# A change to a kernel

A Trainium2 kernel in Tile. Each change is traced through the code before it is run; then its result is given, and at the end why.

## The inputs

From the reference program:

~~~python
D_MODEL = 1024
BATCH = 1
SEQ = 256
DEPTH = 4
N_MEM = 256
HEAD_DIM = 64
N_MIX_HEADS = 12
MIX_WIDTH = N_MIX_HEADS * HEAD_DIM
N_MEM_HEADS = 4
MEM_WIDTH = N_MEM_HEADS * HEAD_DIM
D_FF = 2816
CHUNK = 128
BLOCK_Q = 128
ROPE_THETA = 10000.0
DILATED_GROUPS = ((128, 1), (512, 4), (2048, 16))
HEADS_PER_DIL_GROUP = N_MIX_HEADS // len(DILATED_GROUPS)
DIL_OUT_WIDTH = HEADS_PER_DIL_GROUP * HEAD_DIM
RMS_EPS = 1e-6
LN_EPS = 1e-5
NEG_INF = -1e30
ATTN_SCALE = HEAD_DIM ** -0.5
MAX_POS_OFFSET = 1024
N_NORMS = 6
N_A = (DEPTH + 2) // 3
N_B = (DEPTH + 1) // 3
N_C = DEPTH // 3
A_IN = 2 * MIX_WIDTH + MEM_WIDTH
A_OUT = MIX_WIDTH + MEM_WIDTH
B_IN = 3 * MIX_WIDTH + MEM_WIDTH
B_OUT = DIL_OUT_WIDTH + MEM_WIDTH
C_IN = 3 * MIX_WIDTH + N_MIX_HEADS + MEM_WIDTH
C_OUT = MIX_WIDTH + MEM_WIDTH
kernel_name = 'hybrid_interleaved_gmlp_dilated_fox_macaron'
_drawn_inputs = setup_inputs
def setup_inputs(seed: int = 0) -> dict:
    key = jax.random.key(seed)
    ks = jax.random.split(key, 20)
    f32 = jnp.float32
    def dense(k, shape, fan_in):
        return jax.random.normal(k, shape, f32) * fan_in ** -0.5
    def gain(k, shape):
        return 1.0 + 0.02 * jax.random.normal(k, shape, f32)
    x = jax.random.normal(ks[0], (BATCH, SEQ, D_MODEL), f32)
    mem = jax.random.normal(ks[1], (BATCH, N_MEM, D_MODEL), f32)
    offset = jax.random.randint(ks[2], (BATCH, 1), 0, MAX_POS_OFFSET, dtype=jnp.int32)
    positions = (offset + jnp.arange(SEQ, dtype=jnp.int32)[None, :]).astype(jnp.int32)
    return {
        'x': x,
        'mem': mem,
        'positions': positions,
        'norm_g': gain(ks[3], (DEPTH, N_NORMS, D_MODEL)),
        'mem_norm_g': gain(ks[4], (DEPTH, D_MODEL)),
        'w_mem_kv': dense(ks[5], (DEPTH, D_MODEL, 2 * MEM_WIDTH), D_MODEL),
        'ffn_w_gate_up': dense(ks[6], (DEPTH, 2, D_MODEL, 2 * D_FF), D_MODEL),
        'ffn_w_down': dense(ks[7], (DEPTH, 2, D_FF, D_MODEL), D_FF),
        'a_w_in': dense(ks[8], (N_A, D_MODEL, A_IN), D_MODEL),
        'a_spatial_w': dense(ks[9], (N_A, N_MIX_HEADS, CHUNK, CHUNK), CHUNK),
        'a_spatial_b': gain(ks[10], (N_A, N_MIX_HEADS, CHUNK)),
        'a_v_norm_g': gain(ks[11], (N_A, MIX_WIDTH)),
        'a_w_out': dense(ks[12], (N_A, A_OUT, D_MODEL), A_OUT),
        'b_w_in': dense(ks[13], (N_B, D_MODEL, B_IN), D_MODEL),
        'b_w_out': dense(ks[14], (N_B, B_OUT, D_MODEL), B_OUT),
        'c_w_in': dense(ks[15], (N_C, D_MODEL, C_IN), D_MODEL),
        'c_forget_bias': jax.random.uniform(ks[16], (N_C, N_MIX_HEADS), f32, 1.0, 5.0),
        'c_w_out': dense(ks[17], (N_C, C_OUT, D_MODEL), C_OUT),
    }
def setup_inputs(seed=0):
    import zlib
    import numpy as np
    out = dict(_drawn_inputs(seed))
    spreads = {}
    factors = {'mem_norm_g': 7.029, 'a_spatial_b': 3.575, 'a_v_norm_g': 5.807}
    for name, (base, spread) in spreads.items():
        noise = np.random.default_rng([zlib.crc32(name.encode()), seed]).standard_normal(out[name].shape)
        drawn = base * np.exp(spread * noise) if base else spread * noise
        out[name] = __import__('jax').numpy.asarray(drawn.astype(out[name].dtype))
    for name, factor in factors.items():
        out[name] = (out[name] * factor).astype(out[name].dtype)
    return out
~~~

## The kernel

This version passes the check below. Parts that the changes do not touch are left out, as marked.

~~~python
from collections import deque
from contextlib import ExitStack
import numpy as np
import concourse.bass as bass
import concourse.tile as tile
from concourse import mybir
from concourse._compat import with_exitstack
F32 = mybir.dt.float32
F32R = mybir.dt.float32r
I32 = mybir.dt.int32
BF16 = mybir.dt.bfloat16
AF = mybir.ActivationFunctionType
ALU = mybir.AluOpType
AX = mybir.AxisListType
P = 128
SEQ = 256
D = 1024
KD = D // P
DFF = 2816
NF = DFF // P
DEPTH = 4
NH = 12
HD = 64
MIX = NH * HD
MEMW = 256
EPS = 1e-6
# ... lines 27 to 32 left out
def pairs(*cols):
    return tuple((c, c + P) for c in cols)
MIX_GROUPS = {
    0: [((768, 1280),), ((1280, 1536),)],
    1: [pairs(0, 256, 512, 768), pairs(1024, 1280, 128, 384), ((1536, 2048),), ((2048, 2304),),
        pairs(640, 896, 1152, 1408)],
    2: [((1536, 2048),), ((2048, 2316),)],
}
# ... lines 41 to 47 stand in the diff
    order = [("g0", l, f, i) for i in range(4)] + [("u0", l, f, i) for i in range(4)]
    nd = 0
    for j in range(GRP, NF):
        order += [("G", l, f, j), ("U", l, f, j)]
        if j >= 7 and nd < NF - HELD:
            order.append(("D", l, f, nd))
            nd += 1
    while nd < NF:
        order.append(("D", l, f, nd))
        nd += 1
    return order
def group_units(width):
    per = 1024 // width
    k = 0
    while k < KD:
        n = min(per, KD - k)
        yield k, n
        k += n
def group_width(rng):
    return sum(b - a for a, b in rng)
# ... lines 68 to 94 left out
def pack_weights(i):
    w_in = {0: i["a_w_in"][0], 1: i["b_w_in"][0], 2: i["c_w_in"][0], 3: i["a_w_in"][1]}
    w_out = {0: i["a_w_out"][0], 1: i["b_w_out"][0], 2: i["c_w_out"][0], 3: i["a_w_out"][1]}
    def rows(w, k, n):
# ... lines 99 to 107 left out
        elif c in ("G", "U"):
# ... lines 109 to 128 left out
def constants():
# ... lines 130 to 132 left out
    tri1 = np.concatenate([(s <= t), np.ones((P, P), bool)], axis=1).astype(np.float32)
# ... lines 134 to 143 left out
class Trunk:
    def __init__(self, ctx, tc, io):
        self.ctx, self.tc, self.nc, self.io = ctx, tc, tc.nc, io
# ... lines 147 to 149 left out
        self.main = pool("main")
        self.small = pool("small", 4)
        self.ps = pool("ps", space=bass.MemoryType.PSUM)
# ... lines 153 to 163 left out
        self.bg = deque()
    def rot(self, *shape):
        t = self.ps.tile([P, 512], F32, tag="rot", name="rot", bufs=4)
        return t
    def acc(self):
        return self.ps.tile([P, 1024], F32, tag="acc", name="acc", bufs=2)
# ... lines 170 to 187 left out
    def pump(self, lag=1, most=2):
        while most and self.split_n < len(self.plan) and self.split_n < self.released + RING - lag:
            self.split_next()
            most -= 1
    def split(self, hi, lo, src):
        self.nc.scalar.activation(out=hi, in_=src, func=AF.Copy)
        self.nc.vector.tensor_tensor(out=lo, in0=src, in1=hi.bitcast(F32), op=ALU.subtract)
    def take(self, *key):
        assert self.plan[self.taken] == key, (self.plan[self.taken], key)
        while not self.ready:
            self.split_next()
        a, b = unit_shape(key)
        self.taken += 1
        return tuple(t[:, :a * b].rearrange("p (a b) -> p a b", a=a) for t in self.ready.popleft())
    def slot(self, free=0):
        self.released += free
        if self.bg:
            self.bg.popleft()()
        self.pump()
# ... lines 207 to 214 left out
    def rows_chunk(self, out, x, k, t, w, kk, start, stop):
        lh = tuple(v[:, k, t * P:(t + 1) * P] for v in x)
        self.mm3(out, lh, tuple(v[:, kk, :] for v in w), start, stop)
    def cols_unit(self, out, x, w):
        for k in range(KD):
            self.mm3(out, tuple(v[:, k, :] for v in w), tuple(v[:, k, :] for v in x), k == 0, k == KD - 1)
    def rsqrt(self, out, ss, eps_tile):
        g = self.nc.gpsimd
        g.tensor_tensor(out=out, in0=ss, in1=eps_tile, op=ALU.add)
        g.tensor_tensor(out=out, in0=out, in1=self.neghalf, op=ALU.pow)
    def gain(self, l, n, tag):
        t = self.main.tile([P, D], F32, tag=tag, name=tag)
        self.nc.sync.dma_start(out=t, in_=self.io["norm_g"][l, n].partition_broadcast(P))
        return t
    def ln_stages(self, st, t, ps, post_scale, post_eps, gpost, gpre):
# ... lines 230 to 232 left out
        junk = lambda: self.main.tile([P, D], BF16, tag="junk", name="junk")
        ss = self.small.tile([P, 1], F32, tag="ss", name="ss")
# ... lines 235 to 238 left out
        def rows():
            if st["rows"] is None:
                st["rows"] = self.main.tile([P, 2, D], F32, tag="rows", name="rows")
# ... lines 242 to 259 left out
    def transpose_rows(self, rows, xt, t, n=KD):
        nc = self.nc
        for k0 in range(0, n, 4):
            ps = self.rot()
            for k in range(k0, k0 + 4):
                nc.tensor.transpose(ps[:, (k - k0) * P:(k - k0 + 1) * P], rows[:, k * P:(k + 1) * P], self.ident)
            src = ps.rearrange("p (k t) -> p k t", k=4)
            self.split(xt[0][:, k0:k0 + 4, t * P:(t + 1) * P], xt[1][:, k0:k0 + 4, t * P:(t + 1) * P], src)
    def new_xt(self, a="xth", b="xtl"):
        return tuple(self.main.tile([P, KD, SEQ], F32R, tag=n, name=n) for n in (a, b))
    def boundary(self, ys, post, pre):
        st = {}
        gpost = None if post is None else post[0]
        scale, eps = (None, None) if post is None else post[1:]
# ... lines 274 to 287 stand in the diff
        self.x = [c.tile([P, D], F32, name=f"x{t}") for t in range(2)]
        self.ident = c.tile([P, P], F32, name="ident")
        nc.sync.dma_start(out=self.x[0], in_=io["x"][:P, :])
        self.gpre = self.gain(0, 0, "gpre")
        nc.sync.dma_start(out=self.ident, in_=io["ident"])
        self.load_next()
        nc.sync.dma_start(out=self.x[1], in_=io["x"][P:, :])
        for _ in range(RAW - 1):
            self.load_next()
        self.neghalf = c.tile([P, 1], F32, name="neghalf")
        self.eps1 = c.tile([P, 1], F32, name="eps1")
        self.eps16 = c.tile([P, 1], F32, name="eps16")
        nc.gpsimd.memset(self.neghalf, -0.5)
# ... lines 301 to 308 stand in the diff
        self.tri1 = c.tile([P, SEQ], F32, name="tri1")
        self.mg = c.tile([P, DEPTH * KD], F32, name="mg")
        self.R = c.tile([P, SEQ], F32, name="R")
        self.r_mem = c.tile([P, 2], F32, name="r_mem")
# ... lines 313 to 331 stand in the diff
                d = fp.tile([P, SEQ], F32, tag="memf", name="memf", bufs=2)
                nc.vector.tensor_scalar(out=d[:, :P], in0=self.ident, scalar1=self.r_mem[:, t:t + 1], scalar2=None,
# ... lines 334 to 340 stand in the diff
        self.sin = c.tile([P, 2, HD], F32, name="sin")
        H = HD // 2
        pi = fp.tile([P, 2], I32, name="pi")
        pf = fp.tile([P, 2], F32, name="pf")
        inv = fp.tile([P, H], F32, name="inv")
        a, b, kt = (fp.tile([P, 2, H], F32, name=n) for n in ("ra0", "rb0", "rk0"))
# ... lines 347 to 379 left out
    def ffn(self, l, f, post_next, pre_next, last=False):
        nc, tc = self.nc, self.tc
        with tc.tile_pool(name=f"ffn{l}{f}", bufs=1, reuse_waits="tile") as fp:
# ... lines 383 to 386 left out
            def group0(t):
# ... lines 388 to 396 left out
                nc.vector.scalar_tensor_tensor(out=T, in0=T, scalar=1.0, in1=g, op0=ALU.add, op1=ALU.mult)
                u = self.rot()
                if t == 0:
                    held.extend(self.take("u0", l, f, i) for i in range(4))
                for i in range(4):
                    for kk in range(2):
                        k = 2 * i + kk
                        self.rows_chunk(u, xt, k, t, held[4 + i], kk, k == 0, k == 7)
                    self.slot(t)
                nc.vector.tensor_tensor(out=T, in0=T, in1=u, op=ALU.mult)
# ... lines 407 to 419 stand in the diff
            ys = [None, None]
            def hT(j, t):
                if j < GRP:
                    return tuple(h[:, j, t * P:(t + 1) * P] for h in h0)
                return tuple(h[:, t * P:(t + 1) * P] for h in hs[j])
# ... lines 425 to 433 left out
            for j in range(GRP, NF):
# ... lines 435 to 445 left out
                if j == GRP:
                    group0_t(1)
                    ys = [self.acc() for _ in range(2)]
                if j >= 7 and nd < NF - HELD:
                    w = self.take("D", l, f, nd)
                    for t in range(2):
                        down(nd, t, w)
                    nd += 1
                    self.slot(1)
            held = [self.take("D", l, f, j) for j in range(nd, NF)]
# ... lines 456 to 463 stand in the diff
            turn(1)
        if last:
            for t in range(2):
                nc.sync.dma_start(out=self.io["out"][t * P:(t + 1) * P, :], in_=self.x[t])
    def mem_chunk(self, k):
        m = self.main.tile([P, SEQ], F32, tag="memraw", name="memraw", bufs=2)
        self.nc.sync.dma_start(out=m, in_=self.io["mem_t"][k * P:(k + 1) * P, :])
        return m
# ... lines 472 to 481 left out
    def mem_kv(self, l):
        nc = self.nc
        km = self.main.tile([P, 2, SEQ], F32, tag="km", name="km")
        vm = self.main.tile([P, 2, SEQ], F32, tag="vm", name="vm")
        ps = self.rot().rearrange("p (a b) -> p a b", a=2)
# ... lines 487 to 490 left out
        ps = self.rot().rearrange("p (a b) -> p a b", a=2)
# ... lines 492 to 503 left out
    def rows_pass(self, held, t, xt):
        n, units = held
        ps = self.rot()
        for k, m, w in units:
            for kk in range(m):
                self.rows_chunk(ps[:, :n], xt, k + kk, t, w, kk, k + kk == 0, k + kk == KD - 1)
            self.slot(t)
        return ps
    def in_rows(self, l, g, xt):
        n = group_width(MIX_GROUPS[l % 3][g])
        ps = [self.rot() for _ in range(2)]
        for k, m in group_units(n):
            w = self.take("R", l, g, k, m)
            for t in range(2):
                for kk in range(m):
# ... lines 519 to 530 stand in the diff
        self.nc.scalar.activation(out=qm, in_=ps, func=AF.Copy, scale=-0.125)
        return qm
    def weigh(self, p, mn, den):
        nc = self.nc
        nc.scalar.activation(out=p, in_=p, func=AF.Exp, scale=-1.0, bias=mn, accum_out=den)
        rd = self.small.tile([P, 1], F32, tag="rd", name="rd")
        nc.vector.reciprocal(out=rd, in_=den)
        nc.vector.tensor_scalar(out=p, in0=p, scalar1=rd, scalar2=None, op0=ALU.mult)
# ... lines 539 to 550 left out
    def pair_steps(self, mp, blk, q, k, v, i, vcol, yt, soft, o, tiles, last):
        nc = self.nc
        def step(t):
# ... lines 554 to 576 left out
    def mem_steps(self, mp, qm, km, vm, yt, blk):
        nc = self.nc
        ops = {}
        def soft(p, sp, i, t, w):
            mn = self.small.tile([P, 2], F32, tag="mn", name="mn")
            nc.vector.tensor_reduce(out=mn, in_=sp[:, :, :SEQ], axis=AX.X, op=ALU.min)
            den = self.small.tile([P, 2], F32, tag="md", name="md")
            rd = self.small.tile([P, 2], F32, tag="mrd", name="mrd")
            for e in range(2):
                nc.scalar.activation(out=p[:, e, :], in_=sp[:, e, :SEQ], func=AF.Exp, scale=-1.0, bias=mn[:, e:e + 1],
                                     accum_out=den[:, e:e + 1])
            nc.vector.reciprocal(out=rd, in_=den)
            for e in range(2):
                nc.vector.tensor_scalar(out=p[:, e, :], in0=p[:, e, :], scalar1=rd[:, e:e + 1], scalar2=None, op0=ALU.mult)
        def o(i, t):
            if i == 0:
                ops[t] = self.rot()[:, :2 * P].rearrange("p (a b) -> p a b", a=2)
            return ops[t][:, i, :]
        def last(i, t):
            if i == 1:
# ... lines 597 to 617 stand in the diff
        w = o["w"][j]
        a = tuple(v[:, j, t * P:(t + 1) * P] for v in o["yt"])
        for x, y in ((a[0], w[0]), (a[0], w[1]), (a[1], w[0])):
            for h in range(2):
                self.nc.tensor.matmul(o["y"][t][:, h * 512:(h + 1) * 512], x, y[:, 0, h * 512:(h + 1) * 512],
# ... lines 623 to 635 stand in the diff
        with self.tc.tile_pool(name=f"mix{l}", bufs=1, reuse_waits="tile") as mp:
            getattr(self, "mix_" + kind)(mp, l, j, self.xt)
    def gains(self, l):
        return self.gain(l, 3, "gpost"), self.gain(l, 4, "gpre")
    def mix_a(self, mp, l, j, xt):
        nc, io = self.nc, self.io
        sw = mp.tile([P, NH, P], F32, name="sw")
        nc.sync.dma_start(out=sw, in_=io["sw"][j])
        bt = mp.tile([P, 6, P], F32, name="bt")
        for e in range(2):
            nc.sync.dma_start(out=bt[e * HD:(e + 1) * HD], in_=io["sb"][j, e].partition_broadcast(HD))
        vg = mp.tile([P, MIX], F32, name="vg")
        nc.sync.dma_start(out=vg, in_=io["vg"][j].partition_broadcast(P))
        vr = mp.tile([P, 2, MIX], F32, name="vr")
        ut = mp.tile([P, 6, SEQ], F32, name="ut")
# ... lines 651 to 657 stand in the diff
        def norm(t):
            bs = self.small.tile([P, 3, 6], F32, tag="bs", name="bs", bufs=2)
            for i in range(3):
                nc.vector.bn_stats(out=bs[:, i, :], in_=vr[:, t, i * 256:(i + 1) * 256])
            mv = self.small.tile([P, 2], F32, tag="mv", name="mv", bufs=2)
            nc.vector.bn_aggr(out=mv, in_=bs)
            r = self.small.tile([P, 1], F32, tag="vr", name="vr_", bufs=2)
            nc.vector.tensor_scalar(out=r, in0=mv[:, 1:2], scalar1=4.0, scalar2=16 * LN_EPS, op0=ALU.mult, op1=ALU.add)
# ... lines 666 to 678 stand in the diff
        a = self.rows_pass(held[0], 1, xt)
        b = self.rows_pass(held[1], 1, xt)
# ... lines 681 to 693 stand in the diff
            for pr in range(2):
                for c in range(2):
                    for e in range(2):
                        h = 4 * i + 2 * pr + e
                        nc.tensor.matmul(m[e * HD:(e + 1) * HD, pr, c, :], vr[:, c, h * HD:(h + 1) * HD], sw[:, h, :],
                                         start=True, stop=True)
            g = mp.tile([P, 2, 2, P], F32, tag="z2", name="g", bufs=2)
            nc.vector.tensor_tensor(out=g, in0=m, in1=bt[:, 2 * i:2 * i + 2, :].unsqueeze(2).to_broadcast([P, 2, 2, P]),
                                    op=ALU.add)
            gf = g.rearrange("p h c d -> p (h c d)")
# ... lines 704 to 718 stand in the diff
        nc.sync.dma_start(out=mask, in_=self.io["mask_b"])
        qk = mp.tile([P, 12, SEQ], F32, name="qk")
        vr = mp.tile([P, 2, MIX], F32, name="vr")
        H = HD // 2
        def rope(ps, t):
            a = mp.tile([P, 512], F32, tag="p", name="ra", bufs=4)
            b = mp.tile([P, 512], F32, tag="p", name="rb", bufs=4)
            p3, a3, b3 = (v.rearrange("p (h d) -> p h d", d=HD) for v in (ps, a, b))
            nc.vector.tensor_tensor(out=a3, in0=p3, in1=self.cos[:, t, :].unsqueeze(1).to_broadcast([P, 8, HD]), op=ALU.mult)
            for lo, hi in ((0, H), (H, HD)):
                nc.vector.tensor_tensor(out=b3[:, :, lo:hi], in0=p3[:, :, H - lo:HD - lo],
                                        in1=self.sin[:, t, lo:hi].unsqueeze(1).to_broadcast([P, 8, H]), op=ALU.mult)
            nc.vector.tensor_tensor(out=a, in0=a, in1=b, op=ALU.add)
            return a
        def turn(c0, nq, a, t):
            ps = self.rot().rearrange("p (k c) -> p k c", k=4)
            for k in range(4):
                nc.tensor.transpose(ps[:, k, :], a[:, k * P:(k + 1) * P], self.ident)
            for c, d, f in ((0, nq, -0.125), (nq, 4, 1.0)):
                if d > c:
                    nc.scalar.activation(out=qk[:, c0 + c:c0 + d, t * P:(t + 1) * P], in_=ps[:, c:d, :], func=AF.Copy,
                                         scale=f)
        def turn1(a, t):
            ps = self.rot().rearrange("p (k c) -> p k c", k=4)
            for k in range(4):
                nc.tensor.transpose(ps[:, k, :], a[:, k * P:(k + 1) * P], self.ident)
            for c, d, f in ((0, 2, 1.0), (2, 4, -0.125)):
                nc.scalar.activation(out=qk[:, 4 + c:4 + d, t * P:(t + 1) * P], in_=ps[:, c:d, :], func=AF.Copy, scale=f)
        h0 = self.take_rows(l, 0)
        r0 = rope(self.rows_pass(h0, 0, xt), 0)
# ... lines 749 to 755 stand in the diff
        r0 = rope(self.rows_pass(h0, 1, xt), 1)
        r1 = rope(self.rows_pass(h1, 1, xt), 1)
        ps = self.in_rows(l, 2, xt)
        turn(0, 3, r0, 1)
# ... lines 760 to 769 stand in the diff
            w = nk * P
            c0 = 0 if sp == 0 else 6
            def qi(g):
                return (0, 1, 2, 6, 7, 8)[3 * sp + g]
# ... lines 774 to 789 left out
            def T():
                s["pt"] = []
                for e in range(2):
                    pt = mp.tile([P, 6, P], F32, tag="pt", name="bpt", bufs=2)
                    self.turn_probs([s["p"][e][:, g, b * P:(b + 1) * P] for g in range(3) for b in range(nk)], pt)
                    s["pt"].append(pt)
            def V():
                o = self.rot()[:, :P]
                for b in range(3 * nk):
                    for e in range(2):
                        c = (4 * (b // nk) + 2 * sp + e) * HD
                        nc.tensor.matmul(o[e * HD:(e + 1) * HD], vr[:, b % nk, c:c + HD], s["pt"][e][:, b, :],
# ... lines 802 to 823 stand in the diff
        nc.sync.dma_start(out=mask, in_=self.io["mask_c"])
        fb = mp.tile([P, NH], F32, name="fb")
        nc.sync.dma_start(out=fb, in_=self.io["fbias"][j].partition_broadcast(P))
        qT = mp.tile([P, 6, SEQ], F32, name="qT")
        kT = mp.tile([P, 6, SEQ], F32, name="kT")
        vr = mp.tile([P, 2, MIX], F32, name="vr")
        lf = mp.tile([P, 2, NH], F32, name="lf")
        ta = mp.tile([P, 2, NH], F32, name="ta")
        ct = mp.tile([NH, SEQ], F32, name="ct")
        cr = mp.tile([P, 2, NH], F32, name="cr")
        cb = mp.tile([P, NH, SEQ], F32, name="cb")
        def evac(ps, t):
            nc.scalar.activation(out=vr[:, t, 0:512], in_=ps[0], func=AF.Copy)
            nc.vector.tensor_tensor(out=lf[:, t, :], in0=ps[1][:, 256:268], in1=fb, op=ALU.add)
            nc.scalar.activation(out=vr[:, t, 512:768], in_=ps[1][:, 0:256], func=AF.Copy)
        h0 = self.take_rows(l, 0)
        a = self.rows_pass(h0, 0, xt)
# ... lines 841 to 847 stand in the diff
        nc.scalar.activation(out=ta, in_=lf, func=AF.Abs)
        nc.scalar.activation(out=ta, in_=ta, func=AF.Exp, scale=-1.0)
        nc.scalar.activation(out=ta, in_=ta, func=AF.Ln, bias=1.0)
        nc.vector.scalar_tensor_tensor(out=lf, in0=lf, scalar=0.0, in1=ta, op0=ALU.min, op1=ALU.subtract)
        def sums():
            tri, ones = self.tri1[:, :P], self.tri1[:, P:]
            a = self.rot()
            nc.tensor.matmul(a[:NH, :SEQ], lf[:, 0, :], self.tri1, start=True, stop=False)
            nc.tensor.matmul(a[:NH, P:SEQ], lf[:, 1, :], tri, start=False, stop=True)
            nc.scalar.activation(out=ct, in_=a[:NH, :SEQ], func=AF.Copy)
            b = self.rot()
            nc.tensor.matmul(b[:, 0:NH], tri, lf[:, 0, :], start=True, stop=True)
            nc.tensor.matmul(b[:, NH:2 * NH], ones, lf[:, 0, :], start=True, stop=False)
            nc.tensor.matmul(b[:, NH:2 * NH], tri, lf[:, 1, :], start=False, stop=True)
            nc.vector.tensor_copy(out=cr, in_=b[:, :2 * NH].rearrange("p (t h) -> p t h", t=2))
# ... lines 863 to 876 stand in the diff
            for e in range(2):
                h = 2 * i + e
                pe = p[:, e, :w]
                mn = self.small.tile([P, 1], F32, tag="bmn", name="cmn")
                den = self.small.tile([P, 1], F32, tag="bden", name="cden")
                nc.vector.scalar_tensor_tensor(out=pe, in0=sp[:, e, :w], scalar=cr[:, t, h:h + 1], in1=cb[:, h, :w],
                                               op0=ALU.subtract, op1=ALU.add)
                nc.vector.tensor_tensor_reduce(out=pe, in0=pe, in1=mask[:, SEQ - w:], scale=1.0, scalar=3e38,
                                               op0=ALU.add, op1=ALU.min, accum_out=mn)
                self.weigh(pe, mn, den)
        def out(i, t):
            if t == 0:
# ... lines 889 to 909 stand in the diff
        for l in range(DEPTH):
            self.ffn(l, 0, (1,), (l, 2))
            self.mixer(l, nj[l % 3])
            nj[l % 3] += 1
            last = l == DEPTH - 1
            self.ffn(l, 1, (5,), None if last else (l + 1, 0), last)
@with_exitstack
def trunk_kernel(ctx: ExitStack, tc: tile.TileContext, io):
    Trunk(ctx, tc, io).run()
def kernel(**inputs):
    import concourse.bacc as bacc
    from concourse.bass_utils import run_bass_kernel_spmd
    i = {k: np.asarray(v) for k, v in inputs.items()}
    host = {
# ... lines 924 to 929 stand in the diff
        "sb": i["a_spatial_b"].reshape(2, 6, 2, P).transpose(0, 2, 1, 3),
        "vg": i["a_v_norm_g"],
        "fbias": i["c_forget_bias"],
# ... lines 933 to 936 left out
    arrays, io = {}, {}
    for name, a in host.items():
        a = np.ascontiguousarray(a)
        arrays[f"in_{name}"] = a
        io[name] = nc.dram_tensor(f"in_{name}", a.shape, mybir.dt.from_np(a.dtype), kind="ExternalInput").ap()
    io["out"] = nc.dram_tensor("out_x", (SEQ, D), F32, kind="ExternalOutput").ap()
# ... lines 943 to 946 left out
~~~

## The check

Each version is built for the chip and then run in the instruction-level simulator with its race detector on. The run must end, and the outputs must be finite and agree with the reference within bounds. A version can fail by a data race, a semaphore race, a deadlock, NaN or inf, wrong values, a read of memory that it has not written, or a refusal by the build. The simulator fills memory that was never written with NaN and refuses most reads of bytes that still belong to an earlier tile. Tile gives a tile its slot at its first write; tiles of one tag take their slots in the order in which the code first writes them, while other ready work may be reordered; a deadlock over slots is found when the kernel is built.

## Change 1, to the kernel above

~~~diff
--- before.py
+++ after.py
@@ -41,7 +41,7 @@
 MIX_COLS = {
     0: [1536, 1664] + [P * i for i in range(6)],
     1: [2304, 2432],
-    2: [P * i + MIX * j for i in range(6) for j in range(2)] + [2316, 2444],
+    2: [2316, 2444] + [P * i + MIX * j for i in range(6) for j in range(2)],
 }
 N_OUT = {0: 8, 1: 4, 2: 8}
 def ffn_chunks(l, f):
@@ -274,14 +274,11 @@
         def turn(t):
             for stage in self.ln_stages(st, t, None if ys is None else ys[t], scale, eps, gpost, pre):
                 stage()
-            if pre is not None:
-                if t == 0:
-                    self.xt = self.new_xt()
-                go = lambda: self.transpose_rows(st["rows"][:, t, :], self.xt, t)
-                if t == 0:
-                    go()
-                else:
-                    self.second = go
+        def trans(t):
+            if t == 0:
+                self.xt = self.new_xt()
+            self.transpose_rows(st["rows"][:, t, :], self.xt, t)
+        self.trans = trans
         return turn
     def setup(self):
         nc, io, c = self.nc, self.io, self.const
@@ -301,8 +298,9 @@
         nc.gpsimd.memset(self.eps1, EPS)
         nc.gpsimd.memset(self.eps16, 16 * EPS)
         turn = self.boundary(None, None, self.gpre)
-        for t in range(2):
-            turn(t)
+        turn(0)
+        self.trans(0)
+        turn(1)
         self.pump(most=RING)
     def setup2(self, fp):
         nc, io, c = self.nc, self.io, self.const
@@ -313,19 +311,13 @@
         def loads():
             nc.sync.dma_start(out=self.tri1, in_=io["tri1"])
             nc.sync.dma_start(out=self.mg, in_=io["mem_g"])
-        def squares():
-            ps = [self.rot() for _ in range(2)]
-            for k in range(KD):
-                m = self.mem_chunk(k)
-                sq = fp.tile([P, SEQ], F32, tag="memf", name="memf", bufs=2)
-                nc.scalar.activation(out=sq, in_=m, func=AF.Square, scale=1 / 32)
-                for t in range(2):
-                    nc.tensor.matmul(ps[t][:, 0:2], sq[:, t * P:(t + 1) * P], self.tri1[:, P:P + 2], start=(k == 0),
-                                     stop=(k == KD - 1))
-            for t in range(2):
-                nc.vector.tensor_scalar(out=self.r_mem[:, t:t + 1], in0=ps[t][:, 0:1], scalar1=EPS, scalar2=None,
-                                        op0=ALU.add)
-            nc.gpsimd.tensor_tensor(out=self.r_mem, in0=self.r_mem, in1=self.neghalf.to_broadcast([P, 2]), op=ALU.pow)
+        def squares(t):
+            m = fp.tile([P, D], F32, tag="memrow", name="memrow", bufs=1)
+            nc.sync.dma_start(out=m, in_=io["mem"][t * P:(t + 1) * P, :])
+            ss = self.small.tile([P, 1], F32, tag="ss", name="ss")
+            nc.scalar.activation(out=self.main.tile([P, D], BF16, tag="junk", name="junk"), in_=m, func=AF.Square,
+                                 scale=1 / 32, accum_out=ss)
+            self.rsqrt(self.r_mem[:, t:t + 1], ss, self.eps1)
         def inverse():
             ps = self.rot()
             for t in range(2):
@@ -334,7 +326,7 @@
                                         op0=ALU.mult)
                 nc.tensor.matmul(ps[:, t * P:(t + 1) * P], self.tri1[:, P:2 * P], d[:, :P], start=True, stop=True)
             nc.vector.tensor_copy(out=self.R, in_=ps[:, :SEQ])
-        return [loads, squares, inverse]
+        return [loads, lambda: squares(0), lambda: squares(1), inverse]
     def rope_tables(self, fp):
         nc, io, c = self.nc, self.io, self.const
         self.cos = c.tile([P, 2, HD], F32, name="cos")
@@ -407,13 +399,17 @@
             def group0_t(t):
                 self.transpose_rows(hrow[t], h0, t, GRP)
             group0(0)
-            self.second()
+            self.trans(1)
             group0(1)
             group0_t(0)
             if (l, f) == (0, 0):
                 self.bg.extend(self.setup2(fp) + self.rope_tables(fp))
-            gpost = self.gain(l, post_next[0], "gpost")
-            gpre = self.gain(*pre_next, "gpre") if pre_next else None
+            g = {"pre": None}
+            def gains():
+                g["post"] = self.gain(l, post_next[0], "gpost")
+                if pre_next:
+                    g["pre"] = self.gain(*pre_next, "gpre")
+            self.bg.append(gains)
             if f == 0:
                 self.bg.extend(self.mem_gained(l))
             hs = {}
@@ -456,8 +452,10 @@
             for j in range(nd, NF):
                 down(j, 0, held[j - nd])
                 self.slot()
-            turn = self.boundary(ys, (gpost, 1 / 16, self.eps16), gpre)
+            turn = self.boundary(ys, (g["post"], 1 / 16, self.eps16), g["pre"])
             turn(0)
+            if not last:
+                self.trans(0)
             for j in range(nd, NF):
                 down(j, 1, held[j - nd])
                 self.slot(1)
@@ -519,12 +517,21 @@
                     self.rows_chunk(ps[t][:, :n], xt, k + kk, t, w, kk, k + kk == 0, k + kk == KD - 1)
             self.slot(1)
         return ps
+    def cols_halves(self, l, c, xt, done):
+        s = {}
+        def half(i):
+            if i == 0:
+                s["ps"] = self.rot().rearrange("p (a b) -> p a b", a=2)
+            self.cols_unit(s["ps"][:, i, :], xt, self.take("C", l, c + i))
+            self.slot(1)
+            if i == 1:
+                done(s["ps"])
+        return [lambda: half(0), lambda: half(1)]
     def in_cols(self, l, c, xt):
-        ps = self.rot().rearrange("p (a b) -> p a b", a=2)
-        for i in range(2):
-            self.cols_unit(ps[:, i, :], xt, self.take("C", l, c + i))
-            self.slot(1)
-        return ps
+        got = []
+        for f in self.cols_halves(l, c, xt, got.append):
+            f()
+        return got[0]
     def q_mem(self, l, c0, xt):
         qm = self.main.tile([P, 2, SEQ], F32, tag="qm", name="qm")
         ps = self.in_cols(l, c0, xt)
@@ -597,21 +604,25 @@
                 self.split(yt[0][:, blk:blk + 2, t * P:(t + 1) * P], yt[1][:, blk:blk + 2, t * P:(t + 1) * P], ops[t])
         a, b = (self.pair_steps(mp, blk, qm, km, vm, i, 0, yt, soft, o, lambda t: 2, last) for i in range(2))
         return [a[0], b[0]], [a[1], b[1]]
-    def weave(self, steps, fill, ahead=1):
-        n = len(steps)
-        for i in range(min(ahead, n)):
-            steps[i][0]()
-        for i in range(n):
-            if i + ahead < n:
-                steps[i + ahead][0]()
-            for f in fill.get(i, ()):
-                f()
-            steps[i][1]()
-            steps[i][2]()
-            self.pump()
-    def out_first(self, l, n, yt):
+    def weave(self, seq):
+        for x in seq:
+            if isinstance(x, tuple):
+                step, part = x
+                if part == "s":
+                    step[0]()
+                else:
+                    step[1]()
+                    step[2]()
+                    self.pump()
+            else:
+                x()
+    def out_first(self, l, n, yt, post, pre):
         o = {"w": [], "y": [self.acc()], "n": n, "yt": yt}
-        return o, [lambda j=j: self.out_step(l, o, 0, j) for j in range(n)]
+        for j in range(n):
+            self.out_step(l, o, 0, j)
+        o["turn"] = self.boundary(o["y"], (post, 1 / 32, self.eps1), pre)
+        o["turn"](0)
+        return o
     def out_step(self, l, o, t, j):
         if t == 0:
             o["w"].append(self.take("O", l, j))
@@ -623,13 +634,12 @@
                                       start=(j == 0 and x is a[0] and y is w[0]),
                                       stop=(j == o["n"] - 1 and x is a[1]))
         self.slot(t)
-    def out_rest(self, l, o, post, pre):
+    def out_rest(self, l, o):
         o["y"].append(self.acc())
-        turn = self.boundary(o["y"], (post, 1 / 32, self.eps1), pre)
-        turn(0)
+        self.trans(0)
         for j in range(o["n"]):
             self.out_step(l, o, 1, j)
-        turn(1)
+        o["turn"](1)
     def mixer(self, l, j):
         kind = "abc"[l % 3]
         self.pbufs = (3, 4, 3)[l % 3]
@@ -651,7 +661,7 @@
         def gelu(ps, n, dst):
             z = mp.tile([P, 512], F32, tag="z2", name="z2", bufs=2)[:, :n]
             nc.scalar.activation(out=z, in_=ps, func=AF.Square)
-            nc.vector.tensor_scalar(out=z, in0=z, scalar1=0.044715, scalar2=1.0, op0=ALU.mult, op1=ALU.add)
+            nc.gpsimd.tensor_scalar(out=z, in0=z, scalar1=0.044715, scalar2=1.0, op0=ALU.mult, op1=ALU.add)
             nc.vector.tensor_tensor(out=z, in0=z, in1=ps, op=ALU.mult)
             nc.scalar.activation(out=z, in_=z, func=AF.Tanh, scale=float(np.sqrt(2 / np.pi)))
             nc.vector.scalar_tensor_tensor(out=dst, in0=z, scalar=1.0, in1=ps, op0=ALU.add, op1=ALU.mult)
@@ -666,13 +676,13 @@
             nc.gpsimd.tensor_tensor(out=r, in0=r, in1=self.neghalf, op=ALU.pow)
             nc.vector.scalar_tensor_tensor(out=vr[:, t, :], in0=vr[:, t, :], scalar=mv[:, 0:1], in1=vg,
                                            op0=ALU.subtract, op1=ALU.mult)
-            nc.vector.tensor_scalar(out=vr[:, t, :], in0=vr[:, t, :], scalar1=r, scalar2=None, op0=ALU.mult)
+            nc.gpsimd.tensor_scalar(out=vr[:, t, :], in0=vr[:, t, :], scalar1=r, scalar2=None, op0=ALU.mult)
         held = [self.take_rows(l, 0)]
         first = [self.rows_pass(held[0], 0, xt)]
         held.append(self.take_rows(l, 1))
         first.append(self.rows_pass(held[1], 0, xt))
         km, vm = self.mem_kv(l)
-        self.second()
+        self.trans(1)
         gpost, gpre = self.gains(l)
         gelu(first[0], 512, vr[:, 0, 0:512])
         gelu(first[1][:, :256], 256, vr[:, 0, 512:768])
@@ -681,13 +691,12 @@
         gelu(a, 512, vr[:, 1, 0:512])
         gelu(b[:, :256], 256, vr[:, 1, 512:768])
         qm = self.q_mem(l, 0, xt)
-        nc.vector.tensor_tensor(out=sw, in0=sw, in1=self.tri1[:, :P].unsqueeze(1).to_broadcast([P, NH, P]), op=ALU.mult)
+        nc.gpsimd.tensor_tensor(out=sw, in0=sw, in1=self.tri1[:, :P].unsqueeze(1).to_broadcast([P, NH, P]), op=ALU.mult)
         nc.vector.tensor_scalar(out=bt, in0=bt, scalar1=0.5, scalar2=None, op0=ALU.mult)
         for t in range(2):
             norm(t)
         yt = self.new_xt("mgh", "mgl")
-        def gate(i):
-            ps = self.in_cols(l, 2 + 2 * i, xt)
+        def gate(i, ps):
             gelu(ps.rearrange("p a b -> p (a b)"), 512, ut[:, 2 * i:2 * i + 2, :].rearrange("p a b -> p (a b)"))
         def mixing(i):
             m = self.rot().rearrange("p (h c d) -> p h c d", h=2, c=2)
@@ -704,15 +713,15 @@
             nc.vector.tensor_tensor(out=gf, in0=gf, in1=ut[:, 2 * i:2 * i + 2, :].rearrange("p a b -> p (a b)"), op=ALU.mult)
             self.split(*(v[:, 2 * i:2 * i + 2, :].rearrange("p a b -> p (a b)") for v in yt), gf)
         m0, m1 = self.mem_steps(mp, qm, km, vm, yt, 6)
-        o = {}
-        def start_out():
-            o["o"], todo = self.out_first(l, 8, yt)
-            for f in todo:
-                f()
-        self.weave(m0 + m1, {0: [lambda: gate(0)], 1: [lambda: gate(1), lambda: mixing(0)],
-                             2: [lambda: gate(2), lambda: mixing(1)], 3: [lambda: mixing(2)]})
-        start_out()
-        self.out_rest(l, o["o"], gpost, gpre)
+        u = [self.cols_halves(l, 2 + 2 * i, xt, lambda ps, i=i: gate(i, ps)) for i in range(3)]
+        self.weave([
+            (m0[0], "s"), u[0][0], (m0[1], "s"), u[0][1], (m0[0], "v"), u[1][0], (m0[1], "v"), u[1][1],
+            lambda: mixing(0), (m1[0], "s"), u[2][0], lambda: mixing(1), (m1[1], "s"), u[2][1], (m1[0], "v"),
+            lambda: mixing(2),
+        ])
+        o = self.out_first(l, 8, yt, gpost, gpre)
+        self.weave([(m1[1], "v")])
+        self.out_rest(l, o)
     def mix_b(self, mp, l, j, xt):
         nc = self.nc
         mask = mp.tile([P, 3, SEQ], F32, name="mb")
@@ -749,7 +758,7 @@
         h1 = self.take_rows(l, 1)
         r1 = rope(self.rows_pass(h1, 0, xt), 0)
         km, vm = self.mem_kv(l)
-        self.second()
+        self.trans(1)
         gpost, gpre = self.gains(l)
         turn(0, 3, r0, 0)
         turn1(r1, 0)
@@ -760,10 +769,11 @@
         turn1(r1, 1)
         for t in range(2):
             nc.scalar.activation(out=vr[:, t, 0:512], in_=ps[t], func=AF.Copy)
-        ps = self.in_rows(l, 3, xt)
-        for t in range(2):
-            nc.scalar.activation(out=vr[:, t, 512:768], in_=ps[t][:, 0:256], func=AF.Copy)
         yt = self.new_xt("mgh", "mgl")
+        def v_rest():
+            ps = self.in_rows(l, 3, xt)
+            for t in range(2):
+                nc.scalar.activation(out=vr[:, t, 512:768], in_=ps[t][:, 0:256], func=AF.Copy)
         def step(sp, t):
             s = {}
             nk = t + 1
@@ -802,22 +812,31 @@
                                          start=(b == 0), stop=(b == 3 * nk - 1))
                 self.split(*(v[:, sp, t * P:(t + 1) * P] for v in yt), o)
             return S, T, V
-        st = {}
-        def last_group():
-            ps = self.in_rows(l, 4, xt)
-            st["r"] = [rope(ps[t], t) for t in range(2)]
-        def turn_last():
-            for t in range(2):
-                turn(8, 1, st["r"][t], t)
-        last_group()
+        s00, s01, s10, s11 = (step(a, t) for a in range(2) for t in range(2))
+        ps = []
+        n, units = group_width(MIX_GROUPS[1][4]), list(group_units(group_width(MIX_GROUPS[1][4])))
+        def last_group(a, b):
+            if a == 0:
+                ps.extend(self.rot() for _ in range(2))
+            for k, m in units[a:b]:
+                w = self.take("R", l, 4, k, m)
+                for t in range(2):
+                    for kk in range(m):
+                        self.rows_chunk(ps[t][:, :n], xt, k + kk, t, w, kk, k + kk == 0, k + kk == KD - 1)
+                self.slot(1)
+        self.weave([
+            (s00, "s"), v_rest, lambda: last_group(0, 1), (s01, "s"), (s00, "v"), lambda: last_group(1, 3), (s01, "v"),
+            lambda: last_group(3, 4),
+        ])
+        r = [rope(ps[t], t) for t in range(2)]
         qm = self.q_mem(l, 0, xt)
-        turn_last()
+        for t in range(2):
+            turn(8, 1, r[t], t)
         m0, m1 = self.mem_steps(mp, qm, km, vm, yt, 2)
-        self.weave([step(0, 0), step(0, 1), step(1, 0)] + m0 + [step(1, 1)] + m1, {})
-        o, todo = self.out_first(l, 4, yt)
-        for f in todo:
-            f()
-        self.out_rest(l, o, gpost, gpre)
+        self.weave([(s10, "s"), (m0[0], "s"), (s10, "v"), (m0[1], "s"), (m0[0], "v"), (s11, "s"), (m0[1], "v")])
+        o = self.out_first(l, 4, yt, gpost, gpre)
+        self.weave([(m1[0], "s"), (s11, "v"), (m1[1], "s"), (m1[0], "v"), (m1[1], "v")])
+        self.out_rest(l, o)
     def mix_c(self, mp, l, j, xt):
         nc = self.nc
         mask = mp.tile([P, SEQ], F32, name="mc")
@@ -841,7 +860,7 @@
         h1 = self.take_rows(l, 1)
         evac((a, self.rows_pass(h1, 0, xt)), 0)
         km, vm = self.mem_kv(l)
-        self.second()
+        self.trans(1)
         gpost, gpre = self.gains(l)
         a = self.rows_pass(h0, 1, xt)
         evac((a, self.rows_pass(h1, 1, xt)), 1)
@@ -863,14 +882,10 @@
             d = self.dram.tile([NH, SEQ], F32, name="cd")
             nc.gpsimd.dma_start(out=d, in_=ct)
             nc.gpsimd.dma_start(out=cb, in_=d.rearrange("h s -> (h s)").partition_broadcast(P).rearrange("p (h s) -> p h s", h=NH))
-        def qk(i):
-            ps = self.in_cols(l, 2 * i, xt)
+        def qk(i, ps):
             nc.scalar.activation(out=qT[:, i, :], in_=ps[:, 0, :], func=AF.Copy, scale=-0.125)
             nc.scalar.activation(out=kT[:, i, :], in_=ps[:, 1, :], func=AF.Copy)
-        qk(0)
-        sums()
-        qk(1)
-        qk(2)
+        qm = self.q_mem(l, 0, xt)
         yt = self.new_xt("mgh", "mgl")
         ops = {}
         def soft(p, sp, i, t, w):
@@ -889,21 +904,24 @@
                 ops[i] = self.rot()[:, :SEQ]
             return ops[i][:, t * P:(t + 1) * P]
         def last(i, t):
-            if t == 1:
+            if i >= 3:
+                self.split(*(v[:, i, t * P:(t + 1) * P] for v in yt), ops[i][:, t * P:(t + 1) * P])
+            elif t == 1:
                 self.split(yt[0][:, i, :], yt[1][:, i, :], ops[i])
-        steps = []
-        for i in range(6):
-            steps += self.pair_steps(mp, 0, qT, kT, vr, i, 0, yt, soft, out, lambda t: t + 1, last)
-        q = {}
-        def get_q():
-            q["q"] = self.q_mem(l, 12, xt)
-        self.weave(steps[:11], {1: [lambda: qk(3)], 3: [lambda: qk(4)], 5: [lambda: qk(5)], 7: [get_q]})
-        m0, m1 = self.mem_steps(mp, q["q"], km, vm, yt, 6)
-        self.weave(steps[11:] + m0 + m1, {})
-        o, todo = self.out_first(l, 8, yt)
-        for f in todo:
-            f()
-        self.out_rest(l, o, gpost, gpre)
+        m0, m1 = self.mem_steps(mp, qm, km, vm, yt, 6)
+        a = [self.pair_steps(mp, 0, qT, kT, vr, i, 0, yt, soft, out, lambda t: t + 1, last) for i in range(6)]
+        f = [self.cols_halves(l, 2 + 2 * i, xt, lambda ps, i=i: qk(i, ps)) for i in range(6)]
+        self.weave([
+            (m0[0], "s"), f[0][0], (m0[1], "s"), sums, f[0][1], (m0[0], "v"), (m1[0], "s"), f[1][0], (m0[1], "v"),
+            (m1[1], "s"), f[1][1], (m1[0], "v"), f[2][0], (m1[1], "v"), f[2][1],
+            (a[0][0], "s"), (a[0][1], "s"), f[3][0], (a[0][0], "v"), (a[1][0], "s"), f[3][1], (a[0][1], "v"),
+            (a[1][1], "s"), f[4][0], (a[1][0], "v"), (a[2][0], "s"), f[4][1], (a[1][1], "v"),
+            (a[2][1], "s"), f[5][0], (a[2][0], "v"), (a[3][0], "s"), f[5][1], (a[2][1], "v"), (a[4][0], "s"),
+            (a[3][0], "v"), (a[5][0], "s"), (a[4][0], "v"), (a[3][1], "s"), (a[5][0], "v"),
+        ])
+        o = self.out_first(l, 8, yt, gpost, gpre)
+        self.weave([(a[4][1], "s"), (a[3][1], "v"), (a[5][1], "s"), (a[4][1], "v"), (a[5][1], "v")])
+        self.out_rest(l, o)
     def run(self):
         nj = {0: 0, 1: 0, 2: 0}
         self.setup()
@@ -924,6 +942,7 @@
         "x": i["x"][0],
         "pos": i["positions"].reshape(2, P).T,
         "norm_g": i["norm_g"],
+        "mem": i["mem"][0],
         "mem_t": i["mem"][0].T,
         "mem_g": i["mem_norm_g"].reshape(DEPTH * KD, P).T,
         "sw": i["a_spatial_w"].transpose(0, 3, 1, 2),
~~~

### Trace

1. Hunks in order.
- `MIX_COLS[2]`: memory-query columns move to indices 0 and 1.
- `boundary`: `turn` loses its transposes, which become `self.trans(t)`. `setup` calls `turn(0)`, `trans(0)`, `turn(1)`.
- `setup2`: `squares(t)` reads rows from `io["mem"]` into `memrow` (4 KiB, bufs 1), with `ss`, `junk` and `r_mem`.
- `ffn`: `trans(1)` replaces `second()`, the gains move into `bg`, and `trans(0)` follows `turn(0)`.
- `cols_halves`: one "rot" tile stays open between two calls.
- `weave`: takes explicit sequences. `out_first` includes `turn(0)`, and `out_rest` starts with `trans(0)`.
- `mix_a`, `mix_b`, `mix_c`: new orders, and three GpSimd ops in `mix_a`.
- Host: new array `mem`.

2. Columns. Does every take still match the plan's order? In `mix_c` the takes are R0, R1, `mem_kv`, then `q_mem(l, 0, xt)` = C0, C1, then `f[i]` = C(2+2i), C(3+2i), called f00, f01, ..., f51 in sequence, ending at C13, then O. That is ascending over 14 entries. For i=0, C2 is column 0 (q) and C3 is 768 (k). For i=5 they are 640 and 1408. `qk(i, ps)` copies `ps[:, 0, :]` to `qT` and `ps[:, 1, :]` to `kT`, which agrees. The plan builder is left out; it followed ascending c before. `mix_a` takes C0, C1, then C2 to C7. `mix_b` takes R0 to R4, then C0, C1, then O, as before.

3. `self.trans`. Which `st` does each call see? `ffn` calls `trans(1)` before building its own boundary, so it uses the preceding one. A mixer calls `trans(1)` early, then `out_first` installs a new closure, and `out_rest` calls its `trans(0)`. The next `ffn` calls its `trans(1)` after `o["turn"](1)`. Each `rows` half is written before being read. `self.xt` changes only at t=0, when every product over the old `xt` has been issued. For the last FFN `if not last` skips the transpose, and no later `trans(1)` exists.

4. `out_first` builds the boundary over `o["y"]` while that list has one entry. `turn(0)` indexes `ys[0]`. `out_rest` appends to the same list object before `turn(1)` reads `ys[1]`. This closes on list identity.

5. Deferred gains. Can `g["post"]` be missing? `self.bg.append(gains)` runs before the j loop, and each `slot` pops one item. In (0,0) four `setup2` items and the rope items precede it. Trips j=7 to 21 alone offer 44 slots, with more for the held downs, before `self.boundary(ys, (g["post"], ...))`. The rope list's length is left out, but nothing printed makes it approach that. The old `gpost` and `gpre` were last read by the prior `turn(1)`, already issued.

6. `squares(t)`. The row sum of (m/32)² over 1024 columns is the mean square. Partition p is memory row t·128+p, so `r_mem[:, t]` holds the row's value as before. `self.rsqrt` adds `eps1` and raises to `neghalf`, both set in `setup`, on SBUF operands only. The accumulator `ss` is F32; only the discarded output is BF16. `inverse` still reads `tri1`, loaded by the first item. `memrow` with one slot makes the second DMA wait for the first activation. The host key `mem` gives [256, 1024], and `io["mem"]` exists. The space total cannot be formed; growth is 4 KiB in one FFN pool.

7. GpSimd moves. Do any touch PSUM, which the Trainium skill's PSUM page forbids for GpSimd? `z` is an SBUF tile, and the `tensor_scalar` reads only `z`; the product with `ps` stays on Vector. `vr`, `r`, `sw` and `tri1` are SBUF. Cross-engine order comes from tile dependencies.

8. `mix_a` order. Rot tiles: u0 opens, closes; m0[0] "v" opens `ops[0]`; u1 opens beside it; m0[1] "v" needs a transpose tile, making three, then closes `ops[0]`. u2 is open during `mixing(1)`: two. Probability tiles in flight number at most two of three. `mixing(0)` follows gate 0, `mixing(1)` follows gate 1, `mixing(2)` follows gate 2. `out_first` reads t=0 of blocks 0 to 7: all mixings and both m0 steps are done. m1[1] "v" writes only t=1, before `out_rest`.

9. `mix_b`. Does step (0,t) read unwritten data? sp=0 uses q chunks 0, 1, 2; the chunks available are 0 to 7, turned before the weave, with k in 3, 4, 5. sp=1 uses 6, 7, 8 and k 9 to 11, and `turn(8, 1, ...)` precedes s10. V for g=2 reads `vr` columns 512 to 639, which `v_rest` writes before (s00, "v"). Width 512 gives four units; slices 0:1, 1:3, 3:4 cover them, with start only at k=0.

10. `mix_b` slots. `last_group` holds two "rot" tiles across s00 "v" and s01 "v". Two remain for transposes and then `o`, and each is evacuated before the next need. Tag "p": s00 and s01 use 2+2=4, the limit. s00 "v" then s01 "v" free them before `rope` takes a and b twice. Second weave: s10 two, m00 three, then down to one; m01 two, m00 "v" one, s11 three, m01 "v" two; after `out_first`, m10 three. Four is never exceeded. `out_first` reads t=0 of blocks 0 to 3, all written by s00, s10, m00, m01.

11. `mix_c`. `sums` runs while f0's tile is open: three rot tiles at most. `cb` and `cr` are written before a[0][0] "s". qT and kT: pair 3 is ready at f31, before a[3][0] "s"; pair 5 at f51, before a[5][0] "s". Probability tiles reach two of three.

12. The tight place is `ops[3]`, `ops[4]`, `ops[5]`, all open through `out_first`, leaving one rot slot. Does anything there need two? Output products go to "acc", and `turn(0)` no longer transposes. Then a[3][1] "v" transposes in the last slot; `turn_probs` is left out, but sequential chunks fit one, and V writes the existing `ops[3]`, whose split frees it. `trans(0)` comes after a[5][1] "v", with all four free.

13. Splitting `ops[i]` by t: the t=0 group is complete when read. By the PSUM page, a later start clears bits over the bank, not data, and the t=0 half has already been split. Same-bank accesses of two engines are serialized by Tile. Blocks 0 to 2 still split whole at t=1, and a[2][1] "v" precedes `out_first`.

14. "acc": each score tile appears to be consumed inside "s" (the body is left out). `y[0]` is read by `turn(0)` before the later "s" calls, so two slots suffice, and `y[1]` comes after them. The "O" units are held as before, with no takes between `out_first` and `out_rest`.

15. Weighing: no fault follows from the printed lines. The riskiest access is the lone rot slot while `ops[3]` to `ops[5]` are open. It is likely closed by `(a[3][1], "v")` needing only that one slot for its transposes, since V writes the existing `ops[3]`, whose split frees it. The remaining doubt lies in unseen `turn_probs` and the plan. The forecast is a pass.

Verdict before the run: it passes the check (chance of passing: 85 in 100).

### Result

The version passed the check.

## Why change 1 passed

A near version read memory that it had not written, or went out of bounds:

~~~text
RuntimeError: Attempt to read data for sbuf tensor mgh_12209 (id: 1853) accessed memory that's potentially conflicting with
  - mgh_10105 (line 269, id: 1546)
~~~

From that version to this one (the hunks that bear on the fault; 8 others are left out):

~~~diff
--- before.py
+++ after.py
@@ -907,5 +905,5 @@
             return ops[i][:, t * P:(t + 1) * P]
         def last(i, t):
-            if i >= 4:
+            if i >= 3:
                 self.split(*(v[:, i, t * P:(t + 1) * P] for v in yt), ops[i][:, t * P:(t + 1) * P])
             elif t == 1:
~~~

The weakest place is the attention output for pair 3 in `mix_c`. `out_first` multiplies all eight blocks of `yt` at `t = 0`. `(a[3][0], "v")`, `(a[4][0], "v")` and `(a[5][0], "v")` run before it. `(a[3][1], "v")`, `(a[4][1], "v")` and `(a[5][1], "v")` run after it. The rule comes from the code: a pair whose second half runs after `out_first` must write its first half separately.

`if i >= 3:` in `last` does this, splitting each half as its step ends. The other blocks are covered: `(a[2][1], "v")` runs before `out_first`, so pairs 0 to 2 may be split whole at `t == 1`, and `(m0[1], "v")`, whose split comes at `i == 1`, writes blocks 6 and 7 for `t = 0`.

The near version had `if i >= 4:`. Pair 3 then took the `elif t == 1` branch, so block 3 at `t = 0` was written only after `out_first` had read it. The message fits: a read of `mgh_12209` met bytes of the earlier `mgh_10105`. It names the tiles, not the instruction or block, so the reading product is likely `out_step(l, o, 0, 3)`. In the kernel before the change all steps were woven before `out_first`, so splitting at `t == 1` was early enough.

The trace in hindsight. The forecast was right. Step 13 comes nearest to the deciding point: "the t=0 half has already been split", and "a[2][1] "v" precedes `out_first`". It raises this as a question of PSUM bits, though, and does not list what `out_first` reads in `mix_c`. Steps 8 and 10 make that list for `mix_a` and `mix_b`. Step 15 ranks the lone "rot" slot as riskiest, while the near run broke on a read of `yt` bytes not yet written.

Steps 2, 5, 12 and 14 lean on left-out lines (plan, rope list, `turn_probs`, score tiles). The pass settles these doubts for the build and the simulator; nothing here was run on a chip.

To carry over. When a consumer is moved ahead of some producer steps, list every block and half it reads and find the printed write of each before it, especially where one write at the end covers two halves.
